# A change to a kernel

A Trainium2 kernel in raw Bass. Each change is traced through the code before it is run; then its result is given, and at the end why.

## The inputs

From the reference program:

~~~python
D_MODEL = 1024
BATCH = 1
SEQ = 256
DEPTH = 1
CHUNK = 64
EPS = 1e-6
GLA_HEADS = 4
GLA_DK = D_MODEL // 2
GLA_DV = D_MODEL
GLA_HK = GLA_DK // GLA_HEADS
GLA_HV = GLA_DV // GLA_HEADS
GLA_GATE_RANK = 16
GLA_GATE_NORMALIZER = 16.0
SSM_EXPAND = 2
SSM_DINNER = SSM_EXPAND * D_MODEL
SSM_HEADDIM = 64
SSM_HEADS = SSM_DINNER // SSM_HEADDIM
SSM_GROUPS = 8
SSM_HPG = SSM_HEADS // SSM_GROUPS
SSM_DSTATE = 128
SSM_CONV = 4
SSM_CONV_DIM = SSM_DINNER + 2 * SSM_GROUPS * SSM_DSTATE
MOE_GROUPS = 4
MOE_EPG = 8
MOE_EXPERTS = MOE_GROUPS * MOE_EPG
MOE_TOPK = 2
MOE_DFF = 256
N_BRANCH = 2
N_MOD = 6
IN_SIZES = (GLA_DK, GLA_DK, GLA_DV, GLA_DV, GLA_GATE_RANK, SSM_DINNER, SSM_CONV_DIM, SSM_HEADS, N_BRANCH * D_MODEL)
D_IN = GLA_DK + GLA_DK + GLA_DV + GLA_DV + GLA_GATE_RANK + SSM_DINNER + SSM_CONV_DIM + SSM_HEADS + N_BRANCH * D_MODEL
kernel_name = 'hybrid_gla_ssd_hmoe_adaln'
~~~

The reference program's inputs, by name, type and shape:

~~~text
x: float32 [1, 256, 1024]
c: float32 [1, 1024]
ada_w: float32 [1, 1024, 6144]
ada_b: float32 [1, 6144]
norm1_g: float32 [1, 1024]
w_in: float32 [1, 1024, 11312]
gla_w_gk2: float32 [1, 16, 512]
gla_b_gk: float32 [1, 512]
gla_norm_g: float32 [1, 256]
conv_w: float32 [1, 4, 4096]
conv_b: float32 [1, 4096]
dt_bias: float32 [1, 32]
a_log: float32 [1, 32]
d_skip: float32 [1, 32]
ssm_norm_g: float32 [1, 2048]
w_oa: float32 [1, 1024, 1024]
w_ob: float32 [1, 2048, 1024]
w_out: float32 [1, 1024, 1024]
norm2_g: float32 [1, 1024]
router_group_w: float32 [1, 1024, 4]
router_group_b: float32 [1, 4]
router_expert_w: float32 [1, 1024, 32]
router_expert_b: float32 [1, 32]
expert_w1: float32 [1, 4, 8, 1024, 256]
expert_w3: float32 [1, 4, 8, 1024, 256]
expert_w2: float32 [1, 4, 8, 256, 1024]
final_norm_g: float32 [1024]
~~~

## The kernel

This version passes the check below. Parts that the changes do not touch are left out, as marked.

~~~python
from contextlib import ExitStack
import concourse.bass as bass
from concourse import mybir
F32, F32R, I32 = mybir.dt.float32, mybir.dt.float32r, mybir.dt.int32
ALU = mybir.AluOpType
ACT = mybir.ActivationFunctionType
AX_X = mybir.AxisListType.X
P = 128
T = 256
TT = T // P
D = 1024
KD = D // P
# ... lines 13 to 19 left out
E, EG, FF = 32, 8, 256
CW, HC = 512, 256
SLOTS, LOADS, HIGHS = 8, 5, 3
AHEAD = 2
W = 64
JOBS = 2 * T // W
# ... lines 26 to 80 left out
MIX_AT = {n: i for i, n in enumerate(MIX)}
# ... lines 82 to 89 left out
def trunk(nc, x, c, ada_w, ada_b, norm1_g, w_in, gla_w_gk2, gla_b_gk, gla_norm_g, conv_w, conv_b, dt_bias, a_log,
          d_skip, ssm_norm_g, w_oa, w_ob, w_out, norm2_g, router_group_w, router_group_b, router_expert_w,
          router_expert_b, expert_w1, expert_w3, expert_w2, final_norm_g, out):
    with ExitStack() as ctx:
# ... lines 94 to 104 left out
        x_sb = sb2("x_sb", TT, D)
        hT = sb2("hT", KD, T)
        r_k = sb("r_k", 1024)
        r_q = sb("r_q", 1024)
        r_v = sb2("r_v", 2048)
        g_sb = sb2("g_sb", TT, D)
        r_z = sb2("r_z", 4096)
        r_xs = sb2("r_xs", 4096)
        r_bt = sb2("r_bt", 2048)
# ... lines 114 to 116 left out
        r_st = sb2("r_st", 4096)
# ... lines 118 to 120 left out
        k_tm = view(r_k, "p (t d) -> p t d", t=TT)
# ... lines 122 to 126 left out
        BT = view(r_bt, "p (g t) -> p g t", g=SG)
# ... lines 128 to 133 left out
        rhsL = r_st[:, 0:2048].rearrange("p (h s) -> p h s", h=SH)
        gla_st = view(r_st, "p (c h v) -> p c h v", c=NC, h=GH)
        zeros = r_st[:, 2048:2048 + D]
        gateT = view(r_st, "p (m t) -> p m t", m=2 * KD)
# ... lines 138 to 141 left out
        xdd = view(r_bt, "p (b t d) -> p b t d", b=2, t=TT)
        y_tmp = view(r_k, "p (b d) -> p b d", b=2)
        y_off = view(r_q, "p (b d) -> p b d", b=2)
        h_f = r_z[:, 0:2048].rearrange("p (k t) -> p k t", k=KD)
        as_k = lambda name: rounded[name][:].rearrange("p t d -> p (t d)").rearrange("p (k t) -> p k t", t=T)
        flat_k = lambda name: rounded[name][:].rearrange("p (k t) -> p k t", t=T)
        h_parts = rounded["hT"][:], as_k("x_sb")
        oa_parts = flat_k("r_btm"), as_k("g_sb")
        ob_parts = flat_k("r_lm"), flat_k("r_xs")
        mT = view(r_bt, "p (m t) -> p m t", m=KD)
        m_parts = rounded["hT"][:], flat_k("r_bt")
        ada_acc = r_st[:, 3072:4096].rearrange("p (b n) -> p b n", b=2)
        gt1b = view(r_k, "p d -> p d")
        gt2b = view(r_q, "p d -> p d")
        s2b, sh2b = r_ct[:, 0:D], r_ct[:, D:2 * D]
        diag = r_pv[:, 0:2, :]
        m_tmp = r_pv[:, 2, :]
        h2 = view(r_v, "p (t d) -> p t d", t=TT)
        h2_parts = rounded["r_ct"][:].rearrange("p (t d) -> p t d", t=TT), rounded["r_v"][:].rearrange(
            "p (t d) -> p t d", t=TT)
        two = lambda ap: ap.rearrange("p (b k d) -> p b k d", b=2, k=2)
        w2_slot, w2_low, w2_high = two(r_z[:]), two(rounded["r_z"][:]), two(rounded["r_xs"][:])
        w13_high = [v.rearrange("p (k f) -> p k f", k=KD) for v in (
# ... lines 165 to 171 stand in the diff
        up_sb = r_pv[:, 1, :]
        hid_parts = [rounded["r_pv"][:, 2, i * 2 * 2 * W:(i + 1) * 2 * 2 * W].rearrange("p (b f) -> p b f", b=2)
                     for i in range(2)]
        y_row = r_st[0:W, 0:2 * D].rearrange("p (b d) -> p b d", b=2)
        y_two = view(r_lm, "p (t c d) -> p t c d", t=TT, c=2)
        stackA, stackB = r_z[:, 2048:2176], r_z[:, 2176:2304]
        wsm = r_z[:, 2304:2304 + KD * (RANK + SH)].rearrange("p (k n) -> p k n", k=KD)
        gkT, wgk2 = r_z[0:RANK + 1, 2688:2688 + T], r_z[0:RANK + 1, 2944:2944 + 512]
        gk_ls = g_sb[:, 1]
# ... lines 181 to 183 left out
        for name, dims in (("wr", (KD, 36)), ("rb", (36,)), ("lg", (TT, 36)), ("rt", (24, TT, 8)), ("rt4", (TT, 4, EG)),
                           ("mask", (TT, E)), ("rank1", (TT, E)), ("ohG", (2 * TT, E)), ("ohx", (2 * TT, E)),
                           ("cnt", (4, E)), ("jv", (6, JOBS)), ("jp", (TT, JOBS)),
                           ("ix", (8, 2 * TT)), ("ints", (16,))):
# ... lines 188 to 190 left out
            late[name] = r_btm[:, at:at + size]
            if len(dims) > 1:
                letters = "abc"[:len(dims)]
                late[name] = late[name].rearrange("p (" + " ".join(letters) + ") -> p " + " ".join(letters),
                                                  **dict(zip(letters, dims)))
# ... lines 196 to 202 stand in the diff
        hid_s, hid = sq[:, 0:2 * W], sq[:, 2 * W:4 * W]
        newton = sb("newton", 3, 16)
        ident = sb("ident", P)
        same = sb("same", P)
        upto = sb("upto", P)
        after = sb("after", P)
        earlier = sb("earlier", P)
        count = sb("count", W + 1)
        count0, count1 = count[:, 0:W], count[:, 1:W + 1]
# ... lines 212 to 220 left out
        st = sb("st", 16)
# ... lines 222 to 245 left out
        (jobs_ok, x_free, x_loaded, x_pick, x_sel, x_taken, x_up, x_silu, x_hid, x_down, x_lo, x_hi, x_stored, moe_done,
         rows_ok, y_sum, rows_zeroed) = (sem(n) for n in (
            "jobs_ok x_free x_loaded x_pick x_sel x_taken x_up x_silu x_hid x_down x_lo x_hi x_stored moe_done "
            "rows_ok y_sum rows_zeroed").split())
        y_two_ok = [sem(f"y_two_ok{t}") for t in range(TT)]
        s_stack, s_x, s_small, s_rows, s_wr, s_fng = (sem(n) for n in ("s_stack", "s_x", "s_small", "s_rows", "s_wr", "s_fng"))
# ... lines 252 to 255 left out
        (x_sq, xn_done, cact_done, sm_done, a_exp, dt_sp, dA_done, ones_done, conv_step, conv_done,
         silu_done, gk_in, gk_l, gk_done, kdec_done, eac_done, rhs_done, L_done, gO_sq, xdd_done, skip_done,
         y_done, y_sq, ob_done, diag_done, x2_sq, x2n_done, rt_in, rt_e, rt_in2, rt_e2, mask_ok, hid_done,
         x3_sq, fin_done, out_done) = (
            sem(n) for n in (
                "x_sq xn_done cact_done sm_done a_exp dt_sp dA_done ones_done conv_step conv_done silu_done "
                "gk_in gk_l gk_done kdec_done eac_done rhs_done L_done gO_sq xdd_done skip_done y_done y_sq "
                "ob_done diag_done x2_sq x2n_done rt_in rt_e rt_in2 rt_e2 mask_ok hid_done x3_sq fin_done "
# ... lines 264 to 285 left out
        def unit_taken(eng, name, half):
            _, b, turn = unit(name, half)
            eng.wait_ge(bank_free[b], turn + 1)
# ... lines 289 to 320 left out
        def over(ap, n):
            return ap.unsqueeze(len(ap.shape)).to_broadcast([*ap.shape, n])
# ... lines 323 to 334 left out
        def modulate(eng, i):
# ... lines 336 to 339 left out
            if eng is nc.gpsimd:
                for h in range(2):
# ... lines 342 to 348 left out
                    eng.tensor_tensor(acc[h], w[:, 0], w[:, 1], ALU.add).then_inc(ADA_SEM[i], 1)
# ... lines 350 to 366 left out
        def _(sp):
# ... lines 368 to 373 left out
            sp.dma_start(x_sb[:], x[0].rearrange("(t p) d -> p t d", p=P)).then_inc(s_x, 16)
# ... lines 375 to 380 left out
            for i, v in enumerate((dt_bias, a_log, d_skip)):
                sp.dma_start(rows[:, i, :], v[0].partition_broadcast(P)).then_inc(s_rows, 16)
            for n, p_ in enumerate(PIECES):
# ... lines 384 to 386 left out
                if p_ == ("oa", 1, 1, 0):
                    unit_wait(sp, ("gate", 3), 1)
                    sp.dma_start(x_sb[:], x[0].rearrange("(t p) d -> p t d", p=P)).then_inc(s_x, 16)
                if p_ == ("out", 1, 1, 0):
# ... lines 391 to 394 left out
                    sp.dma_start(rb[:, 0:4], router_group_b[0].partition_broadcast(P)).then_inc(s_wr, 16)
                    sp.dma_start(rb[:, 4:36], router_expert_b[0].partition_broadcast(P)).then_inc(s_wr, 16)
# ... lines 397 to 416 left out
            with sp.Fori(1, E // 4) as i:
# ... lines 418 to 422 left out
            for u in range(2):
                wait_turn(sp, down_full, E // 4 - 1, u)
                load_w2(E - 2 + u, u + 2)
            for k in range(4):
                sp.wait_ge(y_stored[k], 16 * (E // 4))
            sp.wait_ge(jobs_ok, 1)
            sp.wait_ge(rows_zeroed, 16 * (JOBS * W // P))
            sp.sem_inc(x_free, 1)
            extra = sp.value_load(jobs_i[0:1, JOBS:JOBS + 1], min_val=0, max_val=JOBS)
            with sp.If(extra > 0):
                with sp.Fori(1, extra + 1) as j:
                    sp.wait_ge(x_free, j)
                    e = sp.value_load(jobs_i[0:1, bass.ds(j - 1, 1)], min_val=0, max_val=E - 1)
# ... lines 436 to 440 left out
                    sp.dma_start(y_rows[bass.ds(j * W + (E - 1) * W, W), :], y_row[:, 0]).then_inc(x_stored, 16)
# ... lines 442 to 444 left out
            for t in range(TT):
                sp.wait_ge(fin_done, t + 1)
                sp.dma_start(out[0, t * P:(t + 1) * P, :], x_sb[:, t]).then_inc(out_done, 16)
            sp.wait_ge(out_done, 16 * TT)
        @block.gpsimd
        def _(pool):
            n = [0]
            def link(ins):
                n[0] += 1
                ins.then_inc(s_pool, 1)
                pool.wait_ge(s_pool, n[0])
# ... lines 456 to 460 left out
            for i in range(JOBS * W // P):
                pool.dma_start(y_rows[E * W + i * P:E * W + (i + 1) * P, :], zeros).then_inc(rows_zeroed, 16)
            link(nc.gpsimd.affine_select(out=ident[:], in_=ident[:], compare_op=ALU.not_equal, fill=1.0, base=0,
                                         pattern=[[-1, P]], channel_multiplier=1))
            for m, w in ((same[:].rearrange("p (j t) -> p j t", j=2), CH), (inch[:], P)):
                link(nc.gpsimd.affine_select(out=m, in_=m, compare_op=ALU.is_ge, fill=0.0, base=0,
                                             pattern=[[-CH, 2], [0, w]], channel_multiplier=1))
                link(nc.gpsimd.affine_select(out=m, in_=m, compare_op=ALU.is_ge, fill=0.0, base=CH - 1,
                                             pattern=[[CH, 2], [0, w]], channel_multiplier=-1))
            link(nc.gpsimd.affine_select(out=upto[:], in_=same[:], compare_op=ALU.is_ge, fill=0.0, base=0,
                                         pattern=[[1, P]], channel_multiplier=-1))
            link(nc.gpsimd.affine_select(out=after[:], in_=same[:], compare_op=ALU.is_ge, fill=0.0, base=-1,
                                         pattern=[[-1, P]], channel_multiplier=1))
            link(nc.gpsimd.memset(earlier[:], 1.0))
            link(nc.gpsimd.affine_select(out=earlier[:], in_=earlier[:], compare_op=ALU.is_ge, fill=0.0, base=-1,
# ... lines 476 to 480 left out
            nc.gpsimd.tensor_tensor(upto1[:], upto[:, 0:CH], upto[:, CH:P], ALU.add).then_inc(s_const, 1)
# ... lines 482 to 489 left out
            for j in range(4):
# ... lines 491 to 498 left out
                src = xs[:, :, j * 512:(j + 1) * 512]
                for t in range(TT):
                    h = slice(8 * j, 8 * j + 8)
                    link(nc.gpsimd.tensor_tensor(heads(xdt[:, b, t]), heads(src[:, t]), over(dt[:, t, h], SP_), ALU.mult))
                    nc.gpsimd.tensor_tensor(heads(xdd[:, b, t]), heads(xdt[:, b, t]), over(dend[:, t, h], SP_),
# ... lines 504 to 512 stand in the diff
                                        ).then_inc(w2_lo, 1)
# ... lines 514 to 519 stand in the diff
                for c_ in range(2):
                    pool.indirect_dma_start(
                        out=y_two[:, t, c_], out_offset=None, in_=y_rows[:, :],
                        in_offset=bass.IndirectOffsetOnAxis(ap=rows_i[:, 2 * t + c_:2 * t + c_ + 1], axis=0)
                    ).then_inc(y_two_ok[t], 16)
        @block.scalar
        def _(act):
            n = [0]
            def link(ins):
                n[0] += 1
                ins.then_inc(s_act, 1)
                act.wait_ge(s_act, n[0])
# ... lines 532 to 542 left out
            for t in range(TT):
                ins = nc.scalar.activation(hT[:].rearrange("p k t -> p (k t)")[:, t * D:(t + 1) * D], x_sb[:, t], ACT.Square,
                                           accum_out=st[:, t:t + 1])
# ... lines 546 to 619 left out
            for i in range(2):
                for t in range(TT):
                    before((("v", i), t))
                    bank = unit_wait(act, ("v", i), t)
                    nc.scalar.copy(v_tm[:, t, i * CW:(i + 1) * CW], bank[:]).then_inc(unit_used(("v", i), t), 1)
# ... lines 625 to 629 left out
            for i in range(2):
                for t in range(TT):
                    before((("g", i), t))
                    bank = unit_wait(act, ("g", i), t)
                    nc.scalar.activation(g_sb[:, t, i * CW:(i + 1) * CW], bank[:], ACT.Silu).then_inc(
                        unit_used(("g", i), t), 1)
            def gla_squares():
                for t in range(TT):
                    for hp in range(2):
                        before(("gO", t, hp))
                        bank = mix_wait(act, ("gO", t, hp))
                        for a in range(2):
                            if t or hp or a:
                                act.wait_ge(gO_sq, 4 * t + 2 * hp + a)
                            nc.scalar.activation(sq[:], bank[:, a * HV:(a + 1) * HV], ACT.Square,
                                                 accum_out=gss[:, 0, t, 2 * hp + a:2 * hp + a + 1]).then_inc(gO_sq, 1)
            def ssd_squares(j):
                for t in range(TT):
                    act.wait_ge(y_done, 2 * j + t + 1)
                    for a in range(2):
# ... lines 650 to 654 left out
                        nc.scalar.activation(sq[:], z_tm[:, t, g * 256:(g + 1) * 256], ACT.Square,
                                             accum_out=sss[:, 0, t, g:g + 1]).then_inc(y_sq, 1)
            for i in range(4):
                for t in range(TT):
                    before((("z", i), t))
                    bank = unit_wait(act, ("z", i), t)
                    nc.scalar.activation(z_tm[:, t, i * CW:(i + 1) * CW], bank[:], ACT.Silu).then_inc(
# ... lines 662 to 666 left out
            for i in range(4):
# ... lines 668 to 675 left out
                if i == 1:
                    for j in range(4):
                        before(("oaT", j))
                        bank = mix_wait(act, ("oaT", j))
                        for a in range(2):
                            m = 2 * j + a
                            ins = nc.scalar.mul(oa_parts[0][:, m], bank[:, a * T:(a + 1) * T],
                                                col("gla_g", m % 2))
                        ins.then_inc(oa_hi, 1)
            for i in range(8):
                before(("obT", i))
                bank = mix_wait(act, ("obT", i))
                for a in range(2):
                    m = 2 * i + a
                    ins = nc.scalar.mul(ob_parts[0][:, m], bank[:, a * T:(a + 1) * T], col("ssm_g", m))
                ins.then_inc(ob_hi, 1)
            for i in range(4):
                before((("ob", i // 2), i % 2))
# ... lines 694 to 705 stand in the diff
                nc.scalar.copy(hT[:, 2 * i:2 * i + 2].rearrange("p k t -> p (k t)"), bank[:]).then_inc(
                    mix_used(("x2T", i)), 1)
            for t in range(TT):
                act.wait_ge(x2n_done, TT)
                nc.scalar.copy(h2_parts[0][:, t], h2[:, t]).then_inc(h2_hi, 1)
# ... lines 711 to 745 left out
            def four_experts(i, last=False):
                for c_ in range(4):
                    left = 3 - c_ if last else 4
                    if c_ % 2 == 0 and left >= 2:
                        take_selected(i, c_ // 2 + 1)
                    if left >= 1:
                        take_up(i, c_ + 1)
                    output_low(i, c_, i * 4 + c_)
                    if left >= 1:
                        silu_of(i, c_ + 1)
                    if left >= 3:
                        w13_high_parts(i, c_ + 3)
                    if left >= 2:
                        w2_high_part(i, c_ + 2)
            for h in range(2):
                unit_taken(act, ("ob", 1), h)
# ... lines 762 to 769 left out
            four_experts(0)
            with act.Fori(1, E // 4 - 1) as i:
                four_experts(i)
            four_experts(E // 4 - 1, last=True)
            act.wait_ge(jobs_ok, 1)
            extra = act.value_load(jobs_i[0:1, JOBS:JOBS + 1], min_val=0, max_val=JOBS)
# ... lines 776 to 786 left out
            for t in range(TT):
# ... lines 788 to 790 left out
                nc.scalar.activation(sq_d, x_sb[:, t], ACT.Square, accum_out=st[:, 4 + t:5 + t]).then_inc(x3_sq, 1)
        @block.vector
        def _(dve):
            n = [0]
            def link(ins):
                n[0] += 1
                ins.then_inc(s_dve, 1)
                dve.wait_ge(s_dve, n[0])
# ... lines 799 to 811 left out
            def before(name):
                while split[0] < min(PIECES_OF[name] + AHEAD, len(SPLITS)):
# ... lines 814 to 816 left out
                    nc.vector.tensor_tensor(low_of(p_), slot_of(p_), high_of(p_).bitcast(F32), ALU.subtract).then_inc(
                        lo_ok, 1)
            def modulation_out(i):
                before(("ada", i))
                bank = mix_wait(dve, ("ada", i))
                nc.vector.tensor_tensor(mod[:, 4 * i:4 * i + 4], bank[:, 0:4], col("ada_b", 4 * i, 4), ALU.add).then_inc(
                    mix_used(("ada", i)), 1)
            nc.vector.memset(gkT, 1.0).then_inc(ones_done, 1)
            nc.vector.memset(st[:, 12:13], 0.0).then_inc(hid_done, 1)
# ... lines 826 to 830 left out
            for t in range(TT):
                nc.vector.tensor_scalar(xn[:, t], x_sb[:, t], st[:, t:t + 1], None, ALU.mult).then_inc(xn_done, 1)
# ... lines 833 to 835 left out
            for i in range(4):
                bank = mix_wait(dve, ("ada", i))
                nc.vector.tensor_tensor(mod[:, 4 * i:4 * i + 4], bank[:, 0:4], col("ada_b", 4 * i, 4), ALU.add).then_inc(
# ... lines 839 to 843 left out
            for k in range(KD):
                nc.vector.tensor_scalar(h_f[:, k], hT[:, k], mod[:, 8 + k:9 + k], mod[:, k:k + 1], ALU.mult,
                                        ALU.add).then_inc(h_full, 1)
# ... lines 847 to 851 left out
            def small_out():
# ... lines 853 to 857 left out
                nc.vector.tensor_tensor(dt, bank[:, T:T + TT * SH].rearrange("p (t h) -> p t h", t=TT),
                                        rows[:, 0:1, :].to_broadcast([P, TT, SH]), ALU.add).then_inc(mix_used("small"), 1)
# ... lines 860 to 946 left out
            dve.wait_ge(rows_zeroed, 16 * (JOBS * W // P))
# ... lines 948 to 980 left out
            for j in range(4):
# ... lines 982 to 994 left out
                for t in range(TT):
# ... lines 996 to 998 left out
                    nc.vector.tensor_tensor(heads(y_off[lo:, t]), heads(off[lo:, :]), over(eacum[lo:, t, hs], SP_),
                                            ALU.mult).then_inc(mix_used(("off", j, t)), 1)
                for t in range(TT):
# ... lines 1002 to 1004 left out
                    nc.vector.tensor_tensor(y_tmp[:, t], dg[:], xs[:, t, j * 512:(j + 1) * 512], ALU.add).then_inc(
# ... lines 1006 to 1008 left out
                    link(nc.vector.tensor_tensor(y_tmp[lo:, t], y_tmp[lo:, t], y_off[lo:, t], ALU.add))
                    before((("z", j), t))
                    unit_taken(dve, ("z", j), t)
                    z = z_tm[:, t, j * 512:(j + 1) * 512]
                    nc.vector.tensor_tensor(z, y_tmp[:, t], z, ALU.mult).then_inc(y_done, 1)
            for i in range(4):
# ... lines 1015 to 1018 left out
                for a in range(2):
                    m = 2 * i + a
                    ins = nc.vector.scalar_tensor_tensor(oa_parts[1][:, m], bank[:, a * T:(a + 1) * T],
                                                         col("gla_g", m % 2), oa_parts[0][:, m].bitcast(F32), ALU.mult, ALU.subtract)
# ... lines 1023 to 1030 left out
            for i in range(8):
# ... lines 1032 to 1034 left out
                for a in range(2):
                    m = 2 * i + a
                    ins = nc.vector.scalar_tensor_tensor(ob_parts[1][:, m], bank[:, a * T:(a + 1) * T],
                                                         col("ssm_g", m), ob_parts[0][:, m].bitcast(F32), ALU.mult, ALU.subtract)
# ... lines 1039 to 1041 left out
            link(nc.vector.scalar_tensor_tensor(mod[:, 32:40], mod[:, 32:40], 1.0, col("norm2", 0, 8), ALU.add, ALU.mult))
            for w in range(4):
                for h in range(2):
                    at = (16, 24, 32, 40)[w] + 4 * h
                    nc.vector.tensor_tensor(diag[:, h].rearrange("p (k q) -> p k q", k=4),
                                            ident[:].unsqueeze(1).to_broadcast([P, 4, P]), over(mod[:, at:at + 4], P),
                                            ALU.mult).then_inc(diag_done, 1)
                for h in range(2):
                    before(("gtb", w, h))
                    bank = mix_wait(dve, ("gtb", w, h))
                    nc.vector.tensor_copy((gt1b, sh2b, s2b, gt2b)[w][:, h * 512:(h + 1) * 512], bank[:]).then_inc(
                        mix_used(("gtb", w, h)), 1)
            for i in range(4):
                for h in range(2):
                    before((("gate", i), h))
                    unit_taken(dve, ("gate", i), h)
            for name in ("oa", "ob"):
                for i in range(2):
                    for h in range(2):
# ... lines 1061 to 1067 left out
                        else:
                            link(nc.vector.tensor_tensor(m_tmp, bank[:], gateT[:, KD + m:KD + m + 2].rearrange(
                                "p m t -> p (m t)"), ALU.mult))
                            nc.vector.tensor_tensor(dst, dst, m_tmp, ALU.add).then_inc(m_full, 1)
                            dve.wait_ge(m_hi, m // 2 + 1)
                            ins = nc.vector.tensor_tensor(
                                m_parts[1][:, m:m + 2].rearrange("p m t -> p (m t)"), dst,
                                m_parts[0][:, m:m + 2].bitcast(F32).rearrange("p m t -> p (m t)"), ALU.subtract)
                        ins.then_inc(unit_used((name, i), h), 1)
                        unit_taken(dve, (name, i), h)
            dve.wait_ge(s_x, 32)
            for i in range(2):
                for t in range(TT):
                    before((("out", i), t))
                    bank = unit_wait(dve, ("out", i), t)
                    xs_ = x_sb[:, t, i * CW:(i + 1) * CW]
                    link(nc.vector.tensor_tensor(m_tmp, bank[:], gt1b[:, i * CW:(i + 1) * CW], ALU.mult))
# ... lines 1085 to 1095 stand in the diff
                nc.vector.tensor_tensor(h2_parts[1][:, t], h2[:, t], h2_parts[0][:, t].bitcast(F32), ALU.subtract).then_inc(
                    h2_lo, 1)
            before("router")
            bank = mix_wait(dve, "router")
            dve.wait_ge(s_wr, 64)
            nc.vector.tensor_tensor(lg, bank[:, 0:TT * 36].rearrange("p (t n) -> p t n", t=TT),
                                    rb.unsqueeze(1).to_broadcast([P, TT, 36]), ALU.add).then_inc(mix_used("router"), 1)
            mix_taken(dve, "router")
            R = [rt[:, i] for i in range(24)]
            def pick(dst, vals, top, w, tmp):
                link(nc.vector.tensor_tensor(tmp[:, :, 0:w], vals, top.to_broadcast([P, TT, w]), ALU.is_equal))
                link(nc.vector.tensor_tensor(tmp[:, :, 0:w], tmp[:, :, 0:w],
                                             w_down[:, 0:w].unsqueeze(1).to_broadcast([P, TT, w]), ALU.mult))
                link(nc.vector.reduce_max(R[23][:, :, 0:1], tmp[:, :, 0:w], AX_X))
                link(nc.vector.tensor_tensor(dst, tmp[:, :, 0:w], R[23][:, :, 0:1].to_broadcast([P, TT, w]), ALU.is_equal))
            link(nc.vector.reduce_max(R[1][:, :, 0:1], lg[:, :, 0:4], AX_X))
            pick(R[2][:, :, 0:4], lg[:, :, 0:4], R[1][:, :, 0:1], 4, R[3])
            nc.vector.tensor_tensor(R[0][:, :, 0:4], lg[:, :, 0:4], R[1][:, :, 0:1].to_broadcast([P, TT, 4]),
                                    ALU.subtract).then_inc(rt_in, 1)
            link(nc.vector.tensor_tensor(rt4, lg[:, :, 4:36].rearrange("p t (g e) -> p t g e", g=4),
                                         over(R[2][:, :, 0:4], EG), ALU.mult))
            link(nc.vector.reduce_sum(R[4], rt4.rearrange("p t g e -> p t e g"), AX_X))
            link(nc.vector.reduce_max(R[5][:, :, 0:1], R[4], AX_X))
            link(nc.vector.tensor_tensor(R[6], R[4], R[5][:, :, 0:1].to_broadcast([P, TT, EG]), ALU.subtract))
            link(nc.vector.memset(R[7][:, :, 0:1], 0.0))
            pick(R[8], R[6], R[7][:, :, 0:1], EG, R[9])
            link(nc.vector.scalar_tensor_tensor(R[10], R[8], -1e30, R[6], ALU.mult, ALU.add))
            link(nc.vector.reduce_max(R[11][:, :, 0:1], R[10], AX_X))
            nc.vector.tensor_copy(R[12][:, :, 0:1], R[11][:, :, 0:1]).then_inc(rt_in2, 1)
            pick(R[13], R[10], R[11][:, :, 0:1], EG, R[14])
            dve.wait_ge(rt_e, 1)
            link(nc.vector.reduce_sum(R[15][:, :, 0:1], R[0][:, :, 0:4], AX_X))
            dve.wait_ge(rt_e2, 1)
            link(nc.vector.tensor_scalar(R[16][:, :, 0:1], R[12][:, :, 0:1], 1.0, None, ALU.add))
            link(nc.vector.tensor_tensor(R[16][:, :, 0:1], R[16][:, :, 0:1], R[15][:, :, 0:1], ALU.mult))
            link(nc.vector.reciprocal(R[17][:, :, 0:1], R[16][:, :, 0:1]))
            link(nc.vector.tensor_tensor(R[18][:, :, 0:1], R[17][:, :, 0:1], R[12][:, :, 0:1], ALU.mult))
            link(nc.vector.tensor_tensor(R[19], R[8], R[13], ALU.add))
            nc.vector.tensor_tensor(mask.rearrange("p t (g e) -> p t g e", g=4), over(R[2][:, :, 0:4], EG),
                                    R[19].unsqueeze(2).to_broadcast([P, TT, 4, EG]), ALU.mult).then_inc(mask_ok, 1)
# ... lines 1136 to 1138 left out
            nc.vector.scalar_tensor_tensor(rank1, bank[:, 0:TT * E].rearrange("p (t e) -> p t e", t=TT), 1.0, mask,
                                           ALU.add, ALU.mult)
            link(nc.vector.tensor_copy(cnt[:, 0], bank[:, TT * E:(TT + 1) * E]))
            def pick(i, d, pair):
                wait_turn(dve, sel_full, i, d - 2)
                nc.vector.tensor_tensor(pickS[:, d % 2], over(rank1[:, :, bass.ds(pair * 2, 2)], W),
                                        count1.unsqueeze(1).unsqueeze(1).to_broadcast([P, TT, 2, W]),
# ... lines 1146 to 1148 left out
            nc.vector.tensor_tensor(fold[:], ident[:, 0:CH], ident[:, CH:P], ALU.add).then_inc(fold_ok, 1)
            def w13_low_parts(i, c_):
                for j in range(2):
                    wait_item(dve, w13_hi, i, 2 * c_ + j, 8)
                    nc.vector.tensor_tensor(rounded["ring"][:, (2 * c_ + j) % 8], ring[:, (2 * c_ + j) % 8],
                                            w13_high[(2 * c_ + j) % 4].bitcast(F32), ALU.subtract).then_inc(w13_lo, 1)
            def selected_low(i, d):
                wait_item(dve, sel_hi, i, d, 2)
                for k in range(2):
                    ins = nc.vector.tensor_tensor(hsel[:, d % 2, 4 * k:4 * k + 4, :, 1], ps[6 + k][:].rearrange(
                        "p (k e r) -> p k e r", k=4, e=2), hsel[:, d % 2, 4 * k:4 * k + 4, :, 0].bitcast(F32), ALU.subtract)
                ins.then_inc(sel_taken[d % 2], 1)
            w13_low_parts(0, 0)
# ... lines 1162 to 1210 stand in the diff
                wait_turn(dve, down_full, i, c_ - 2)
                nc.vector.tensor_tensor(hid, ps[1][:, 2 * W:4 * W], hid_s, ALU.mult).then_inc(hid_mul, 1)
                wait_item(dve, hid_mul, i, c_)
                nc.vector.tensor_copy(hi, hid).then_inc(hid_hi, 1)
                wait_item(dve, hid_hi, i, c_)
                nc.vector.tensor_tensor(lo, hid, hi.bitcast(F32), ALU.subtract).then_inc(hid_ok, 1)
            def output_high(i, c_):
# ... lines 1218 to 1224 stand in the diff
                        if not last:
                            pick(i, c_ // 2 + 2, i * 2 + (c_ // 2 + 2))
                        if left >= 2:
                            selected_low(i, c_ // 2 + 1)
                    output_high(i, c_)
                    if left >= 1:
# ... lines 1231 to 1239 stand in the diff
            dve.wait_ge(jobs_ok, 1)
            extra = dve.value_load(jobs_i[0:1, JOBS:JOBS + 1], min_val=0, max_val=JOBS)
            with dve.If(extra > 0):
                with dve.Fori(1, extra + 1) as j:
                    dve.wait_ge(x_free, j)
                    nc.vector.tensor_tensor(pickS[:, 0, :, 0, :], jp[:, :, bass.ds(j - 1, 1)].to_broadcast([P, TT, W]), count1.unsqueeze(1).to_broadcast([P, TT, W]), ALU.is_equal
# ... lines 1246 to 1250 left out
            for t in range(TT):
                dve.wait_ge(y_two_ok[t], 32)
                link(nc.vector.tensor_scalar(y_two[:, t, 0], y_two[:, t, 0], R[17][:, t, 0:1], None, ALU.mult))
                link(nc.vector.scalar_tensor_tensor(y_two[:, t, 0], y_two[:, t, 1], R[18][:, t, 0:1], y_two[:, t, 0],
                                                    ALU.mult, ALU.add))
                link(nc.vector.tensor_tensor(y_two[:, t, 0], y_two[:, t, 0], gt2b, ALU.mult))
                nc.vector.tensor_tensor(x_sb[:, t], x_sb[:, t], y_two[:, t, 0], ALU.add).then_inc(y_sum, 1)
            dve.wait_ge(s_fng, 16)
            for t in range(TT):
                dve.wait_ge(x3_sq, t + 1)
                rstd(st[:, 4 + t:5 + t], D)
                nc.vector.scalar_tensor_tensor(x_sb[:, t], x_sb[:, t], st[:, 4 + t:5 + t], fng, ALU.mult,
                                               ALU.mult).then_inc(fin_done, 1)
        @block.tensor
        def _(pe):
# ... lines 1266 to 1280 left out
            def split_product(o, l, r, start, stop):
                for n_, (a_, b_) in enumerate(((0, 0), (0, 1), (1, 0))):
# ... lines 1283 to 1292 left out
            def channel_major(u, src):
                n_r = 2 if u[0] == "ob" else 1
                for half in range(2):
                    bank, done = bank_of(u, half)
                    for a in range(2):
                        for r in range(n_r):
                            w = parts((*u, half, r))
                            for k in range(KD):
                                ins = split_product(bank[:, a * T:(a + 1) * T], [v[:, k, a * P:(a + 1) * P] for v in w],
# ... lines 1302 to 1502 left out
            pe.wait_ge(x2n_done, TT)
# ... lines 1504 to 1519 left out
            mm(bank[:, 2 * E:3 * E], ones[:], mask[:, 1], False, True).then_inc(full("pos"), 1)
# ... lines 1521 to 1575 left out
            def four_experts(i, last=False):
                for c_ in range(4):
                    left = 3 - c_ if last else 4
                    if c_ % 2 == 0 and left >= 2:
                        select(i, c_ // 2 + 1)
                    if left >= 1:
                        up_of(i, c_ + 1)
                    down_of(i, c_)
                    if left >= 1:
                        fold_of(i, c_ + 1)
# ... lines 1586 to 1594 left out
            pe.wait_ge(jobs_ok, 1)
# ... lines 1596 to 1623 left out
~~~

## The check

Each version is built for the chip and then run in the instruction-level simulator with its race detector on. The run must end, and the outputs must be finite and agree with the reference within bounds. A version can fail by a data race, a semaphore race, a deadlock, NaN or inf, wrong values, a read of memory that it has not written, or a refusal by the build. The simulator fills memory that was never written with NaN and refuses most reads of bytes that still belong to an earlier tile.

## Change 1, to the kernel above

~~~diff
--- before.py
+++ after.py
@@ -165,7 +165,7 @@
             rounded["g_sb"][:].rearrange("p t d -> p (t d)"), rounded["r_bt"][:], rounded["r_st"][:, 2048:],
             rounded["hT"][:].rearrange("p k t -> p (k t)"))]
         fng = r_k[:, 0:D]
-        sq_d = r_bt[:, 0:D]
+        sq_d = g_sb[:, 0]
         pickS = rounded["r_pv"][:, 0, :].rearrange("p (b t e r) -> p b t e r", b=2, t=TT, e=2)
         hsel = rounded["r_lm"][:].rearrange("p (b k e l r) -> p b k e l r", b=2, k=KD, e=2, l=2)
         x_rows = r_lm[:, 0:KD * W].rearrange("p (k r) -> p k r", k=KD)
@@ -196,7 +196,7 @@
             at += size
         wr, rb, lg, rt, rt4, mask, rank1, ohG, ohx, cnt, jv, jp, ix = (late[k] for k in (
             "wr", "rb", "lg", "rt", "rt4", "mask", "rank1", "ohG", "ohx", "cnt", "jv", "jp", "ix"))
-        jt = r_st[:, 0:3 * JOBS * E].rearrange("p (a b) -> p a b", b=E)
+        jt = r_k[:, 0:3 * JOBS * E].rearrange("p (a b) -> p a b", b=E)
         jobs_i = late["ints"][:, 0:JOBS + 1].bitcast(I32)
         rows_i = late["ints"][:, 12:16].bitcast(I32)
         sq = sb("sq", 256)
@@ -504,9 +504,6 @@
                                             ALU.mult).then_inc(xdd_done, 1)
                     nc.gpsimd.tensor_tensor(heads(src[:, t]), heads(src[:, t]), over(rows[:, 2, h], SP_),
                                             ALU.mult).then_inc(skip_done, 1)
-            for t in range(TT):
-                unit_taken(pool, ("out", 1), t)
-            pool.dma_start(fng, final_norm_g.partition_broadcast(P)).then_inc(s_fng, 16)
             def w2_low_part(i, c_):
                 wait_item(pool, w2_hi, i, c_)
                 nc.gpsimd.tensor_tensor(w2_low[:, c_ % 2], w2_slot[:, c_ % 2], w2_high[:, c_ % 2].bitcast(F32), ALU.subtract
@@ -514,6 +511,8 @@
             with pool.Fori(0, E // 4) as i:
                 for c_ in range(4):
                     w2_low_part(i, c_)
+            pool.wait_ge(jobs_ok, 1)
+            pool.dma_start(fng, final_norm_g.partition_broadcast(P)).then_inc(s_fng, 16)
             pool.wait_ge(rows_ok, 1)
             pool.wait_ge(moe_done, 1)
             for t in range(TT):
@@ -694,12 +693,13 @@
                 act.wait_ge(m_full, i + 1)
                 nc.scalar.copy(m_parts[0][:, 2 * i:2 * i + 2], mT[:, 2 * i:2 * i + 2]).then_inc(m_hi, 1)
             before(PLAN[-1])
-            for t in range(TT):
-                unit_taken(act, ("out", 1), t)
-            for t in range(TT):
-                if t:
-                    act.wait_ge(x2_sq, t)
-                nc.scalar.activation(sq_d, x_sb[:, t], ACT.Square, accum_out=st[:, 2 + t:3 + t]).then_inc(x2_sq, 1)
+            for i in range(2):
+                for t in range(TT):
+                    unit_taken(act, ("out", i), t)
+                    if i or t:
+                        act.wait_ge(x2_sq, 2 * i + t)
+                    nc.scalar.activation(sq_d[:, 0:CW], x_sb[:, t, i * CW:(i + 1) * CW], ACT.Square,
+                                         accum_out=st[:, 2 + 4 * i + t:3 + 4 * i + t]).then_inc(x2_sq, 1)
             for i in range(4):
                 before(("x2T", i))
                 bank = mix_wait(act, ("x2T", i))
@@ -1085,11 +1085,13 @@
                     ins = nc.vector.tensor_tensor(xs_, xs_, m_tmp, ALU.add)
                     ins.then_inc(unit_used(("out", i), t), 1)
                     unit_taken(dve, ("out", i), t)
-            dve.wait_ge(x2_sq, TT)
+                    link(nc.vector.tensor_tensor(h2[:, t, i * CW:(i + 1) * CW], xs_, s2b[:, i * CW:(i + 1) * CW], ALU.mult))
+            dve.wait_ge(x2_sq, 2 * TT)
+            link(nc.vector.tensor_tensor(st[:, 2:4], st[:, 2:4], st[:, 6:8], ALU.add))
             rstd(st[:, 2:4], D)
             for t in range(TT):
-                link(nc.vector.scalar_tensor_tensor(h2[:, t], x_sb[:, t], st[:, 2 + t:3 + t], s2b, ALU.mult, ALU.mult))
-                nc.vector.tensor_tensor(h2[:, t], h2[:, t], sh2b, ALU.add).then_inc(x2n_done, 1)
+                nc.vector.scalar_tensor_tensor(h2[:, t], h2[:, t], st[:, 2 + t:3 + t], sh2b, ALU.mult, ALU.add).then_inc(
+                    x2n_done, 1)
             mix_wait(dve, ("x2T", 3))
             for t in range(TT):
                 dve.wait_ge(h2_hi, t + 1)
@@ -1162,49 +1164,53 @@
             selected_low(0, 0)
             w13_low_parts(0, 1)
             need, upto_e, before_e = cnt[:, 1], cnt[:, 2], cnt[:, 3]
-            link(nc.vector.tensor_scalar(need, cnt[:, 0], W + 0.5, None, ALU.is_ge))
-            for n_w in range(2, T // W):
-                link(nc.vector.scalar_tensor_tensor(need, cnt[:, 0], n_w * W + 0.5, need, ALU.is_ge, ALU.add))
-            link(nc.vector.tensor_tensor_scan(upto_e, need, need, 0.0, ALU.add, ALU.bypass))
-            link(nc.vector.tensor_tensor(before_e, upto_e, need, ALU.subtract))
             wide = lambda ap: ap.unsqueeze(1).to_broadcast([P, JOBS, E])
             nth = over(count0[:, 0:JOBS], E)
             of_job, tmp_j, tmp_k = (jt[:, i * JOBS:(i + 1) * JOBS] for i in range(3))
-            link(nc.vector.tensor_tensor(of_job, wide(before_e), nth, ALU.is_le))
-            link(nc.vector.tensor_tensor(tmp_j, wide(upto_e), nth, ALU.is_gt))
-            link(nc.vector.tensor_tensor(of_job, of_job, tmp_j, ALU.mult))
-            link(nc.vector.tensor_tensor(tmp_j, of_job, wide(count0[:, 0:E]), ALU.mult))
-            link(nc.vector.reduce_sum(jv[:, 0], tmp_j, AX_X))
-            link(nc.vector.tensor_tensor(tmp_k, of_job, wide(before_e), ALU.mult))
-            link(nc.vector.reduce_sum(jv[:, 1], tmp_k, AX_X))
-            link(nc.vector.tensor_tensor(jv[:, 2], count1[:, 0:JOBS], jv[:, 1], ALU.subtract))
-            for t in range(TT):
-                link(nc.vector.tensor_tensor(tmp_j, of_job, wide(rank1[:, t]), ALU.mult))
-                link(nc.vector.reduce_sum(jv[:, 3], tmp_j, AX_X))
-                link(nc.vector.scalar_tensor_tensor(jp[:, t], jv[:, 2], -float(W), jv[:, 3], ALU.mult, ALU.add))
-            nc.vector.tensor_copy(jobs_i[:, 0:JOBS], jv[:, 0])
-            nc.vector.tensor_copy(jobs_i[:, JOBS:JOBS + 1], upto_e[:, E - 1:E]).then_inc(jobs_ok, 1)
-            for c_, hot in enumerate((R[8], R[13])):
-                for t in range(TT):
-                    link(nc.vector.tensor_tensor(ohG[:, 2 * t + c_].rearrange("p (g e) -> p g e", g=4),
-                                                 over(R[2][:, t, 0:4], EG),
-                                                 hot[:, t].unsqueeze(1).to_broadcast([P, 4, EG]), ALU.mult))
-            by_tok = lambda ap: ap.unsqueeze(1).to_broadcast([P, 2 * TT, E])
-            ohx4 = ohx.rearrange("p (t c) e -> p t c e", t=TT)
-            ohG4 = ohG.rearrange("p (t c) e -> p t c e", t=TT)
-            link(nc.vector.tensor_tensor(ohx4, ohG4, rank1.unsqueeze(2).to_broadcast([P, TT, 2, E]), ALU.mult))
-            link(nc.vector.reduce_sum(ix[:, 0], ohx, AX_X))
-            link(nc.vector.tensor_tensor(ohx, ohG, by_tok(count0[:, 0:E]), ALU.mult))
-            link(nc.vector.reduce_sum(ix[:, 1], ohx, AX_X))
-            link(nc.vector.tensor_tensor(ohx, ohG, by_tok(before_e), ALU.mult))
-            link(nc.vector.reduce_sum(ix[:, 2], ohx, AX_X))
-            link(nc.vector.tensor_scalar(ix[:, 3], ix[:, 0], W + 0.5, None, ALU.is_ge))
-            link(nc.vector.scalar_tensor_tensor(ix[:, 4], ix[:, 2], float(E - 1), ix[:, 1], ALU.add, ALU.subtract))
-            link(nc.vector.tensor_tensor(ix[:, 4], ix[:, 4], ix[:, 3], ALU.mult))
-            link(nc.vector.tensor_tensor(ix[:, 4], ix[:, 4], ix[:, 1], ALU.add))
-            link(nc.vector.scalar_tensor_tensor(ix[:, 4], ix[:, 4], float(W), ix[:, 0], ALU.mult, ALU.add))
-            link(nc.vector.tensor_scalar(ix[:, 4], ix[:, 4], -1.0, None, ALU.add))
-            nc.vector.tensor_copy(rows_i, ix[:, 4]).then_inc(rows_ok, 1)
+            def extra_windows():
+                link(nc.vector.tensor_scalar(need, cnt[:, 0], W + 0.5, None, ALU.is_ge))
+                for n_w in range(2, T // W):
+                    link(nc.vector.scalar_tensor_tensor(need, cnt[:, 0], n_w * W + 0.5, need, ALU.is_ge, ALU.add))
+                link(nc.vector.tensor_tensor_scan(upto_e, need, need, 0.0, ALU.add, ALU.bypass))
+                link(nc.vector.tensor_tensor(before_e, upto_e, need, ALU.subtract))
+                link(nc.vector.tensor_tensor(of_job, wide(before_e), nth, ALU.is_le))
+                link(nc.vector.tensor_tensor(tmp_j, wide(upto_e), nth, ALU.is_gt))
+                link(nc.vector.tensor_tensor(of_job, of_job, tmp_j, ALU.mult))
+                link(nc.vector.tensor_tensor(tmp_j, of_job, wide(count0[:, 0:E]), ALU.mult))
+                link(nc.vector.reduce_sum(jv[:, 0], tmp_j, AX_X))
+                link(nc.vector.tensor_tensor(tmp_k, of_job, wide(before_e), ALU.mult))
+                link(nc.vector.reduce_sum(jv[:, 1], tmp_k, AX_X))
+            def ranks_of_extra_windows():
+                link(nc.vector.tensor_tensor(jv[:, 2], count1[:, 0:JOBS], jv[:, 1], ALU.subtract))
+                for t in range(TT):
+                    link(nc.vector.tensor_tensor(tmp_j, of_job, wide(rank1[:, t]), ALU.mult))
+                    link(nc.vector.reduce_sum(jv[:, 3], tmp_j, AX_X))
+                    link(nc.vector.scalar_tensor_tensor(jp[:, t], jv[:, 2], -float(W), jv[:, 3], ALU.mult, ALU.add))
+                nc.vector.tensor_copy(jobs_i[:, 0:JOBS], jv[:, 0])
+                nc.vector.tensor_copy(jobs_i[:, JOBS:JOBS + 1], upto_e[:, E - 1:E]).then_inc(jobs_ok, 1)
+            def rows_of_outputs():
+                for c_, hot in enumerate((R[8], R[13])):
+                    for t in range(TT):
+                        link(nc.vector.tensor_tensor(ohG[:, 2 * t + c_].rearrange("p (g e) -> p g e", g=4),
+                                                     over(R[2][:, t, 0:4], EG),
+                                                     hot[:, t].unsqueeze(1).to_broadcast([P, 4, EG]), ALU.mult))
+                by_tok = lambda ap: ap.unsqueeze(1).to_broadcast([P, 2 * TT, E])
+                ohx4 = ohx.rearrange("p (t c) e -> p t c e", t=TT)
+                ohG4 = ohG.rearrange("p (t c) e -> p t c e", t=TT)
+                link(nc.vector.tensor_tensor(ohx4, ohG4, rank1.unsqueeze(2).to_broadcast([P, TT, 2, E]), ALU.mult))
+                link(nc.vector.reduce_sum(ix[:, 0], ohx, AX_X))
+                link(nc.vector.tensor_tensor(ohx, ohG, by_tok(count0[:, 0:E]), ALU.mult))
+                link(nc.vector.reduce_sum(ix[:, 1], ohx, AX_X))
+                link(nc.vector.tensor_tensor(ohx, ohG, by_tok(before_e), ALU.mult))
+                link(nc.vector.reduce_sum(ix[:, 2], ohx, AX_X))
+            def row_numbers():
+                link(nc.vector.tensor_scalar(ix[:, 3], ix[:, 0], W + 0.5, None, ALU.is_ge))
+                link(nc.vector.scalar_tensor_tensor(ix[:, 4], ix[:, 2], float(E - 1), ix[:, 1], ALU.add, ALU.subtract))
+                link(nc.vector.tensor_tensor(ix[:, 4], ix[:, 4], ix[:, 3], ALU.mult))
+                link(nc.vector.tensor_tensor(ix[:, 4], ix[:, 4], ix[:, 1], ALU.add))
+                link(nc.vector.scalar_tensor_tensor(ix[:, 4], ix[:, 4], float(W), ix[:, 0], ALU.mult, ALU.add))
+                link(nc.vector.tensor_scalar(ix[:, 4], ix[:, 4], -1.0, None, ALU.add))
+                nc.vector.tensor_copy(rows_i, ix[:, 4]).then_inc(rows_ok, 1)
             def hidden(i, c_):
                 hi, lo = (v[:, c_ % 2] for v in hid_parts)
                 wait_item(dve, silu_up, i, c_)
@@ -1218,7 +1224,7 @@
                 wait_turn(dve, down_full, i, c_)
                 wait_turn(dve, y_stored, i, c_ - 2, 16)
                 nc.vector.tensor_copy(y_row[:, c_ % 2, 512:], ps[3 + 2 * (c_ % 2)][0:W, :]).then_inc(y_hi[c_ % 4], 1)
-            def four_experts(i, last=False):
+            def four_experts(i, last=False, between=None):
                 for c_ in range(4):
                     left = 3 - c_ if last else 4
                     if c_ % 2 == 0:
@@ -1231,9 +1237,11 @@
                         hidden(i, c_ + 1)
                     if left >= 3:
                         w13_low_parts(i, c_ + 3)
+                    if between:
+                        between[c_]()
             hidden(0, 0)
             w13_low_parts(0, 2)
-            four_experts(0)
+            four_experts(0, between=(extra_windows, ranks_of_extra_windows, rows_of_outputs, row_numbers))
             with dve.Fori(1, E // 4 - 1) as i:
                 four_experts(i)
             four_experts(E // 4 - 1, last=True)
~~~

### Trace

1. The diff in order.
- `sq_d` moves from `r_bt[:, 0:D]` to `g_sb[:, 0]`.
- `jt` moves from `r_st[:, 0:768]` to `r_k[:, 0:768]` (3*8*32 = 768, and `r_k` has 1024 columns).
- On the Pool queue, the `fng` DMA loses its two `unit_taken(("out", 1), t)` waits. It moves behind the `w2_low_part` loop and waits for `jobs_ok`.
- On ScalarE, the x2 squares become four half-row passes into `st` columns 2, 3, 6, 7, and `x2_sq` ends at 4.
- On VectorE, `h2 = x * s2b` is formed per half inside the out loop. A column add follows, then one fused operation per t.
- The job and row index code is wrapped in four functions, called through `between` in `four_experts(0)`.

2. ScalarE squares, counts. The order is (i,t) = (0,0), (0,1), (1,0), (1,1).
- The waits are none, then `x2_sq` >= 1, 2, 3; each pass increments by 1, so the end value is 4.
- VectorE waits `2 * TT` = 4, which only full completion meets. No printed line still waits for the old value 2.
- The accumulator column `2 + 4 * i + t` gives 2, 3, 6, 7, inside `st`'s 16 columns. The printed users of `st` are 0-1, 4-5 for x3, and 12. Users of 6 and 7 in omitted lines cannot be seen.

3. Is `x_sb` complete when ScalarE reads a half? VectorE writes `xs_` with `ins.then_inc(unit_used(("out", i), t), 1)`. ScalarE executes `unit_taken(act, ("out", i), t)`, a wait on `bank_free[b]` for turn + 1. That value cannot come from a later turn, because a later turn needs the bank freed first. VectorE's next writes go to other (t, i) slices, so none lands on a half being read. The product with `s2b` only reads `xs_`, and two reads do not conflict.

4. What owns `g_sb[:, 0]` at the first square? Its bytes are the low parts in `oa_parts[1]`, read by TensorE for the "oa" units. The ("out", 0) product needs `mT`, built from oa and ob results, and TensorE's matmuls complete in program order. A freed ("out", 0) bank therefore puts the oa reads in the past. The old home `r_bt` would now be wrong, since `m_parts[1]` lies there and ("out", 1) is still being multiplied. The new home avoids that.

5. The next writer of `g_sb` is `w13_high[0]`, filled by `w13_high_parts`. Is the last square finished by then? ScalarE never waits for `x2_sq` 4 directly. It waits `act.wait_ge(x2n_done, TT)` before the `h2_parts[0]` copies, and VectorE increments `x2n_done` only after `x2_sq` reached 4. That orders the two writes, provided the left-out call site follows those copies, as the printed `four_experts` position indicates.

6. The final `sq_d` use writes all of `g_sb[:, 0]`. The old buffer was also a `w13_high` slot (slot 1), the new one is slot 0. The VectorE sum with `y_sum` follows `y_two_ok`, which follows `moe_done` on the Pool queue, and VectorE's own reads of slot 0 precede in its queue. ScalarE's wait there stands in lines 788-790, not shown; its square needs x_sb summed by VectorE before it, so the ordering is presumably on `y_sum`.

7. `h2` written early into `r_v`. The earlier contents are `v_tm`, read by TensorE in GLA, and after it `xdt`, read by TensorE in the SSD products, both before the oa inputs exist. No printed line touches `r_v` during out. `s2b` is written by the gtb w=2 copies, with w=3 copies, oa, ob and several `link` waits on VectorE between. A later own completion waited for covers the earlier one on this strict FIFO, so the read-after-write hazard that the Trainium skill's "VectorE: DVE Perf Modes" warns about for adjacent operations is covered.

8. Each new VectorE instruction against its neighbours.
- `xs_` is written, then `unit_taken(dve, ...)` waits for that increment, then the linked multiply reads it.
- The add of `st[:, 2:4]` and `st[:, 6:8]` is linked before `rstd`.
- `rstd` was already followed immediately by a read of the same columns.
- The final `scalar_tensor_tensor` gives (x*s2b)*r + sh2b, in place at equal addresses. The pointer scalar is [P, 1] and the operands are legal SBUF fp32. Algebra matches the old pair.

9. `h2_parts[0]` lies on `r_ct`, the bytes of `s2b` and `sh2b`. Could ScalarE overwrite `sh2b` before t = 1 reads it? Its copies wait `x2n_done` >= 2, so both fused reads are finished. `h2_parts[1]` is written after `mix_wait(dve, ("x2T", 3))` and `h2_hi`, unchanged.

10. `jt` in `r_k`. The old bytes are `gt1b`, last read in the out loop by linked VectorE operations, so the first `of_job` write is ordered. Staying in `r_st` would have met `y_row`, written from the first `output_high`; the move removes that overlap. `w13_high[2]` starts at `r_st` column 2048 and is unaffected.

11. `fng` covers `r_k[:, 0:1024]`, overlapping `jt`. Who last touches `jt`? `extra_windows` writes `of_job`, `tmp_j`, `tmp_k`, and `ranks_of_extra_windows` reads `of_job` and rewrites and reads `tmp_j` for t = 0 and 1, all linked. The last increments `jobs_ok`. `rows_of_outputs` and `row_numbers` use `ohG`, `ohx`, `ix`, `cnt`, `rank1`, `R[2]`, `R[8]`, `R[13]`, `count0` and `rows_i`, none of them on `jt`. Pool's `wait_ge(jobs_ok, 1)` therefore covers jt and gt1b. VectorE's `wait_ge(s_fng, 16)` remains, so `fng` is loaded before use.

12. Does the move create a cycle? Pool reaches its `jobs_ok` wait after 32 low parts, and `jobs_ok` comes in trip 0, c_ = 1 on VectorE, whose later waits never need `s_fng` before the end. SP, ScalarE and TensorE wait for `jobs_ok` only after their expert loops, as printed. `rows_ok` arrives at c_ = 3 of trip 0, and only Pool waits for it, after the loop. No cycle.

13. `between` in the unrolled trip 0: c_ = 0, 1, 2, 3 call the four functions in the dependency order need/upto/before, jv/jp/jobs, ohG/ix, rows. The Python `n[0]` of `link` counts outside `Fori`, so its values stay exact. Inputs `rank1`, `cnt`, `R[2]`, `R[8]`, `R[13]` live in `late`, on `r_btm`, which no printed expert line overwrites. `before_e` is `cnt[:, 3]` and persists. The redefined `pick` reads `rank1` and writes only `pickS`. VectorE's first `jp` read is in the extra loop, after `jobs_ok`.

14. Weighing: no fault was followed to an end. The riskiest new access is the `fng` DMA over `jt`, closed by `pool.wait_ge(jobs_ok, 1)`, with the early `sq_d` write closed by `unit_taken(act, ("out", i), t)` next. What remains is hidden use of `st[:, 6:8]`, `g_sb` or `r_v` in omitted lines. The forecast is a pass.

Verdict before the run: it passes the check (chance of passing: 87 in 100).

### Result

The version passed the check.

## Why change 1 passed

A near version failed with a data race:

~~~text
RaceCondition: Single-core race (core 0)
WRITE(r_bt) without proper synchronization with prior op READ(r_bt_rounded) which is PE instruction #3249, but this WRITE is only synchronized with PE instructions through #3222.
Prior Instruction I-6865 :  PE Matmult out=[dt.float32@ps2_set:[[512, 128], [1, 256]]] in=[dt.float32r@ring_rounded_set+12288:[[16384, 128], [1, 256]], dt.float32r@r_bt_rounded_set:[[2048, 128], [1, 128]]] start_tensor_calc=False stop_tensor_calc=False tile_size=(128, 128) tile_position=(0, 0) 
[cut]
~~~

From that version to this one:

~~~diff
--- before.py
+++ after.py
@@ -166,5 +166,5 @@
             rounded["hT"][:].rearrange("p k t -> p (k t)"))]
         fng = r_k[:, 0:D]
-        sq_d = r_bt[:, 0:D]
+        sq_d = g_sb[:, 0]
         pickS = rounded["r_pv"][:, 0, :].rearrange("p (b t e r) -> p b t e r", b=2, t=TT, e=2)
         hsel = rounded["r_lm"][:].rearrange("p (b k e l r) -> p b k e l r", b=2, k=KD, e=2, l=2)
~~~

The easiest place to break is the scratch output of the early squares. ScalarE now starts at `unit_taken(act, ("out", i), t)` with i = 0, while TensorE still has the ("out", 1) products to do. Those products read `m_parts[1]`, which is `flat_k("r_bt")`. In the old order both ("out", 1) banks had been taken before any square, and that protected `sq_d = r_bt[:, 0:D]`.

The near version differs only in keeping that line. Its message reports a WRITE of `r_bt` after a READ of `r_bt_rounded` by PE instruction #3249, with the write ordered only through #3222. The cut message does not name the writer. It is likely the first half-row Square, `sq_d[:, 0:CW]`.

`sq_d = g_sb[:, 0]` removes the overlap. Those bytes last served as `oa_parts[1]`. The oa products come before `mT`, which the ("out", 0) product needs, and the Trainium skill's "TensorE: Matmul & The Clock Gate" states that matmuls complete in program order. So a finished ("out", 0) bank puts the oa reads in the past. The deciding rule is in the code plus the message: a wait orders a write only after the matmuls up to that increment.

The trace in hindsight. The forecast was right. Step 4 decided it: it put `m_parts[1]` in `r_bt`, still being multiplied for ("out", 1), and ordered `g_sb` through `mT`. The near version's message confirms that half. Recounted: `x2_sq` ends at 4, `jt` takes 768 columns, Pool makes 32 low parts. Step 6 rested on left-out lines ("presumably on `y_sum`"), step 5 on an unseen call site, and step 2 on unseen users of `st` columns 6 and 7. The passing run settles these for the simulator. It shows nothing about a chip: not run.

To carry over. When a per-unit wait replaces a wait for all units, check every buffer the earlier instruction writes, its scratch output included, against operands that the remaining matmuls still read under another name.
